# A change to a kernel

A Trainium2 kernel in raw Bass. Each change is traced through the code before it is run; then its result is given, and at the end why.

## The inputs

From the reference program:

~~~python
D_MODEL = 2048
BATCH = 1
SEQ = 256
DEPTH = 1
BRANCH_W = D_MODEL // 2
N_BRANCH = 3
RW_HEAD = 64
RW_HEADS = BRANCH_W // RW_HEAD
RW_DECAY_RANK = 64
RW_AAA_RANK = 64
RW_LN_EPS = 64e-5
RW_COLS = 4 * BRANCH_W + RW_DECAY_RANK + RW_AAA_RANK
SSD_HEAD = 64
SSD_HEADS = BRANCH_W // SSD_HEAD
SSD_GROUPS = 4
SSD_STATE = 128
SSD_CONV = 4
SSD_CHUNK = 128
SSD_XBC = BRANCH_W + 2 * SSD_GROUPS * SSD_STATE
SSD_COLS = BRANCH_W + SSD_XBC + SSD_HEADS
SSD_NORM_EPS = 1e-5
SC_CONV = 3
SC_COLS = 4 * BRANCH_W
GATE_COLS = N_BRANCH * D_MODEL
IN_COLS = RW_COLS + SSD_COLS + SC_COLS + GATE_COLS
NORM_EPS = 1e-6
kernel_name = "hybrid_rwkv7_mamba2_shortconv_gated_merge"
_drawn_inputs = setup_inputs
def setup_inputs(seed: int = 0) -> dict:
    key = jax.random.key(seed)
    ks = jax.random.split(key, 24)
    f32 = jnp.float32
    nrm = lambda k, shape, s: jax.random.normal(k, shape, f32) * s
    dt0 = jnp.exp(jax.random.uniform(ks[14], (DEPTH, SSD_HEADS), f32) * (np.log(0.1) - np.log(0.001)) + np.log(0.001))
    return {
        'x': nrm(ks[0], (BATCH, SEQ, D_MODEL), 1.0),
        'norm_w': 1.0 + nrm(ks[1], (DEPTH, D_MODEL), 0.05),
        'w_in': nrm(ks[2], (DEPTH, D_MODEL, IN_COLS), D_MODEL ** -0.5),
        'rw_mu': jax.random.uniform(ks[3], (DEPTH, RW_COLS), f32),
        'rw_w0': jax.random.uniform(ks[4], (DEPTH, BRANCH_W), f32, -6.0, 1.0),
        'rw_w2': nrm(ks[5], (DEPTH, RW_DECAY_RANK, BRANCH_W), 0.5 * RW_DECAY_RANK ** -0.5),
        'rw_a0': nrm(ks[6], (DEPTH, BRANCH_W), 0.5),
        'rw_a2': nrm(ks[7], (DEPTH, RW_AAA_RANK, BRANCH_W), 0.5 * RW_AAA_RANK ** -0.5),
        'rw_kk': 0.85 + nrm(ks[8], (DEPTH, BRANCH_W), 0.05),
        'rw_ka': 1.0 + nrm(ks[9], (DEPTH, BRANCH_W), 0.05),
        'rw_rk': nrm(ks[10], (DEPTH, RW_HEADS, RW_HEAD), 0.1),
        'rw_ln_w': 1.0 + nrm(ks[11], (DEPTH, BRANCH_W), 0.05),
        'rw_ln_b': nrm(ks[12], (DEPTH, BRANCH_W), 0.01),
        'ssd_conv_w': nrm(ks[13], (DEPTH, SSD_CONV, SSD_XBC), SSD_CONV ** -0.5),
        'ssd_conv_b': nrm(ks[15], (DEPTH, SSD_XBC), 0.01),
        'ssd_dt_bias': dt0 + jnp.log(-jnp.expm1(-dt0)),
        'ssd_a_log': jnp.log(jax.random.uniform(ks[16], (DEPTH, SSD_HEADS), f32, 1.0, 16.0)),
        'ssd_d': 1.0 + nrm(ks[17], (DEPTH, SSD_HEADS), 0.1),
        'ssd_norm_w': 1.0 + nrm(ks[18], (DEPTH, BRANCH_W), 0.05),
        'sc_conv_w': nrm(ks[19], (DEPTH, SC_CONV, BRANCH_W), SC_CONV ** -0.5),
        'w_branch': nrm(ks[20], (DEPTH, N_BRANCH, BRANCH_W, D_MODEL), BRANCH_W ** -0.5),
        'w_out': nrm(ks[21], (DEPTH, D_MODEL, D_MODEL), D_MODEL ** -0.5),
        'final_norm_w': 1.0 + nrm(ks[22], (D_MODEL,), 0.05),
    }
def setup_inputs(seed=0):
    import zlib
    import numpy as np
    out = dict(_drawn_inputs(seed))
    spreads = {}
    factors = {'rw_w2': 8.0,
     'rw_kk': 28.144,
     'rw_ka': 4.437,
     'rw_ln_w': 5.436,
     'rw_ln_b': 41.175,
     'ssd_conv_b': 8.0,
     'ssd_d': 2.846,
     'ssd_norm_w': 3.939}
    for name, (base, spread) in spreads.items():
        noise = np.random.default_rng([zlib.crc32(name.encode()), seed]).standard_normal(out[name].shape)
        drawn = base * np.exp(spread * noise) if base else spread * noise
        out[name] = __import__('jax').numpy.asarray(drawn.astype(out[name].dtype))
    for name, factor in factors.items():
        out[name] = (out[name] * factor).astype(out[name].dtype)
    return out
~~~

## The kernel

This version passes the check below. Parts that the changes do not touch are left out, as marked.

~~~python
from contextlib import ExitStack
import numpy as np
import concourse.bass as bass
from concourse import mybir
F32 = mybir.dt.float32
F32R = mybir.dt.float32r
ALU = mybir.AluOpType
ACT = mybir.ActivationFunctionType
AX = mybir.AxisListType
P = 128
D = 2048
T = 256
W = 1024
KT = D // P
CT = W // P
NG, NS = 4, 128
RW0 = 0
RANKS = 4 * W
SSD0 = RANKS + 128
DT0 = SSD0 + 2 * W + 2 * NG * NS
SC0 = DT0 + 16
GATE0 = SC0 + 4 * W
EXP_M_HALF = float(np.exp(-0.5))
RING = 4
KC = 4
CW = 256
OW = 512
OUT_BANK = (2, 0, 2, 0)
X_BANK = (4, 5, 6, 7, 0, 1)
BLK = 16
CL = 64
NC = T // CL
CPB = P // CL
MU, W0, A0, KK, KA, RK, LNW, LNB, NW, SNW = 0, 33, 41, 49, 57, 65, 73, 81, 89, 105
ROWS0 = 113
CVW, CVB, SCW = 128, 192, 208
ROWS1 = 104
PRE_STRIPS = 7
PRE = PRE_STRIPS * 4
ITER = 20
LAST = 12
MAIN_END = PRE + 7 * ITER + LAST
GATES = 12
GATE_Q = 8
GATE_END = MAIN_END + 3 * 4 * GATES
CHUNKS = GATE_END + 8 * 4
PRE_TILES = 2 * PRE_STRIPS
ITER_TILES = 10
LAST_TILES = 6
MAIN_TILES = PRE_TILES + 7 * ITER_TILES + LAST_TILES
SLOTS = 2 * ITER
AHEAD = 2
ORDER = (1, 0, 2, 3)
V_P1 = 18
V_ST = V_P1 + 6
V_XT = V_ST + 1
V_VAR = V_ST + NC
def build_program(nc, x, norm_w, w_in, rw_mu, rw_w0, rw_w2, rw_a0, rw_a2, rw_kk, rw_ka, rw_rk, rw_ln_w, rw_ln_b,
                  ssd_conv_w, ssd_conv_b, ssd_dt_bias, ssd_a_log, ssd_d, ssd_norm_w, sc_conv_w, w_branch, w_out,
                  final_norm_w, out):
    ctx = ExitStack()
    with ctx:
        def sb(name, shape, dt=F32):
            return ctx.enter_context(nc.sbuf_tensor(name, shape, dt))
        def sem(name):
            return ctx.enter_context(nc.semaphore(name))
# ... lines 67 to 84 left out
        def lot(a, n=1):
            return lots[:, a, :] if n == 1 else lots[:, a:a + n, :]
        def flat(a, n):
            return lots[:, a:a + n, :].rearrange("p a t -> p (a t)")
# ... lines 89 to 96 left out
        ksq, nrm, rin, bon = (lot(n) for n in range(13, 17))
# ... lines 98 to 100 left out
        tanhs = lot(19, 2)
# ... lines 102 to 144 left out
        head1 = sb("head1", [P, P])
# ... lines 146 to 150 left out
        lorat = sb("lorat", [P, 2, P])
        lr = sb("lr", [P, T])
# ... lines 153 to 170 left out
        acs_d = nc.dram_tensor("acs_rows", (CT, 2 * T), F32, kind="Internal").ap()
        ps = ctx.enter_context(nc.psum_tensor("ps", [P, 8, 512], F32))
        A, B, C, E = (ps[:, n, :] for n in range(4, 8))
        def side(n):
            return slice(64 * n, 64 * n + 64)
        def quad(n):
            return slice(32 * n, 32 * n + 32)
        def block_at(copy, i, *function):
            return copy(t64[quad(i), :, 32 * (i % 2):32 * (i % 2) + 32].rearrange("p (e b) n -> p e b n", e=2),
                        ps[quad(i), 4:6, 0:64].rearrange("p e (b n) -> p e b n", b=2), *function)
        BANKS = (0, 2, 0, 0, 2)
# ... lines 182 to 215 left out
            def slot_free(c):
                sp.wait_ge(lo_done, c - (RING - 1))
            def strip(c, cols, widths=(P, P), first=False, quarters=range(4)):
                for q in quarters:
                    if not first:
                        slot_free(c + q)
                    for at, c0, w in ((0, cols[0], widths[0]), (P, cols[1], widths[1])):
                        src = w_in[0, q * KC * P:(q + 1) * KC * P, bass.ds(c0, w)].rearrange("(k p) c -> p k c", p=P)
                        sp.dma_start(raw[:, q, :, at:at + w], src).then_inc(raw_in[q], 16)
            def block_chunk(c, slot, src):
                slot_free(c)
                for k in (1, 0):
                    sp.dma_start(raw_o[:, slot, k, :], src(k)).then_inc(raw_in[slot], 16)
            def load_lora(j):
                sp.dma_start(lorat[0:64, 0, :], rw_w2[0, :, bass.ds(j * P, P)]).then_inc(lora_in, 16)
                sp.dma_start(lorat[64:128, 1, :], rw_a2[0, :, bass.ds(j * P, P)]).then_inc(lora_in, 16)
# ... lines 232 to 241 left out
            def load_acs(j):
                sp.dma_start(acb[:].rearrange("p e t -> p (e t)"), acs_d[bass.ds(j, 1), :].broadcast_to([P, 2 * T])
                             ).then_inc(s["acb_in"], 16)
            def main(j, last):
                c = PRE + j * ITER
                strip(c, (SSD0 + W + j * P, SSD0 + j * P))
                strip(c + 4, (SC0 + j * P, SC0 + W + j * P))
                cols = (SC0 + 2 * W + j * P, SC0 + 3 * W + j * P)
                strip(c + 8, cols, quarters=range(0, 1))
                sp.wait_ge(s["ad_ok"], j + 1)
                for q in range(4):
                    sp.dma_start(sol_n[8 * q:8 * q + 8, :, :], ad[:, q, :]).then_inc(s["n_in"], 16)
                strip(c + 8, cols, quarters=range(1, 4))
                if not last:
                    cols = (W + (j + 1) * P, (j + 1) * P)
                    strip(c + 12, cols, quarters=range(0, 1))
                sp.wait_ge(s["sol_tr"], j + 1)
                for q in range(2):
                    sp.dma_start(tb[:, q, :, :], sol_2[8 * q:8 * q + 8, :, :, :]).then_inc(s["t_in"], 16)
                if not last:
                    strip(c + 12, cols, quarters=range(1, 4))
                    sp.wait_ge(s["lora_mm"], j + 1)
                    load_lora(j + 1)
                    sp.wait_ge(s["seg_ok"], j + 1)
                    load_acs(j + 1)
                    strip(c + 16, (2 * W + (j + 1) * P, 3 * W + (j + 1) * P))
# ... lines 268 to 275 left out
                        def src(k):
                            if y < GATE_Q:
                                return w_in[0, (2 * y + k) * P:(2 * y + k + 1) * P, bass.ds(i * OW + (GATE0 + br * D), OW)]
                            kt = 2 * (y - GATE_Q) + k
                            return w_branch[0, br, kt * P:(kt + 1) * P, bass.ds(i * OW, OW)]
# ... lines 281 to 289 left out
            def store(b, lo, hi):
                sp.dma_start(out[0, b * P:(b + 1) * P, lo:hi], z[:, b, lo:hi]).then_inc(s["stored"], 16)
# ... lines 292 to 305 left out
        def _(pool):
# ... lines 307 to 337 left out
            def kk_unit(j):
                pool.wait_ge(s["kk_ok"], j + 1)
                pool.wait_ge(s["kk_rin"], j + 1)
                gp.tensor_tensor(kh, kk, krin, ALU.mult).then_inc(s["kh_ok"], 1)
            def main(j, last):
                pool.wait_ge(s["kh_ok"], j + 1)
                pool.wait_ge(s["sig_wa"], j + 1)
                gp.tensor_tensor(bv, kh, sga[:, 1, :], ALU.mult).then_inc(s["bv_ok"], 1)
                pool.wait_ge(tile_out, j * ITER_TILES + PRE_TILES + 6)
                gp.tensor_tensor(scx[:, 2:2 + T], scb[:, 1, :], scb[:, 2, :], ALU.mult).then_inc(s["sc_cx"], 1)
                if not last:
                    kk_unit(j + 1)
# ... lines 350 to 357 left out
            for j in range(CT):
                last = gp.tensor_tensor(sqs[:, j, :], o[:, 1, j, :], o[:, 1, j, :], ALU.mult)
            last.then_inc(s["sq_ok"], 1)
            pool.wait_ge(s["sq_ok"], 1)
            gp.tensor_tensor(sqs[:, 0:8:2, :], sqs[:, 0:8:2, :], sqs[:, 1:8:2, :], ALU.add).then_inc(s["sq_ok"], 1)
        @block.scalar
        def _(act):
# ... lines 365 to 372 left out
            act.wait_ge(s["x_sq"], 1)
            sc.activation(rowst[:, 2:3], rowst[:, 0:1], ACT.Sqrt, scale=1.0 / D, bias=eps3[:, 0:1]).then_inc(s["x_rt"], 1)
            for h in range(2):
                act.wait_ge(first_x_in[1 + h], 16)
# ... lines 377 to 382 left out
            act.wait_ge(s["x_sq"], 4)
            sc.activation(rowst[:, 3:4], rowst[:, 8:9], ACT.Sqrt, scale=1.0 / D, bias=rowst[:, 9:10]).then_inc(s["x_rt"], 1)
            def split_hi(c, slot, use, width=CW, first=False):
                act.wait_ge(raw_in[slot], use * 32)
                if not first:
                    act.wait_ge(chunk_used, c - (RING - 1))
                sc.activation(whi[:, slot, :, 0:width], raw[:, slot, :, 0:width], ACT.Copy).then_inc(hi_done, 1)
# ... lines 390 to 393 left out
            act.wait_ge(s["prm_ok"], 1)
            def low(strip, t, bank, dst):
                if t == 0:
                    act.wait_ge(tile_done, strip + 1)
                else:
                    act.wait_ge(chunk_used, strip * 4 + 4)
                sc.activation(dst, ps[:, bank + t, T:2 * T], ACT.Copy).then_inc(low_out, 1)
            def first_tap(ch, src, dst):
                sc.activation(dst, src[:, 0:T], ACT.Identity, scale=prm[:, bass.ds(ch + CVW, 1)],
                              bias=prm[:, bass.ds(ch + CVB, 1)]).then_inc(s["tap_ok"], 1)
            def low_shift(a, t, bank, strip):
                low(strip, t, bank, pq[:, ORDER[2 * a + t], 1:1 + T])
            def kept(j, w):
                act.wait_ge(tile_out, PRE_TILES + j * ITER_TILES - 3 + ORDER[w])
                sc.activation(qq[:, w, :], pq[:, w, 1:1 + T], ACT.Copy, scale=omm[:, bass.ds(j + w * CT, 1)]
                              ).then_inc(s["qq_ok"], 1)
            for k in range(KT):
                act.wait_ge(s["x_tr"], k + 1)
                sc.activation(hhi[:, k, :], ps[:, X_BANK[k % 6], 0:T], ACT.Copy,
                              scale=prm[:, NW + k:NW + k + 1]).then_inc(s["h_hi"], 1)
                if k in (3, 7, 11):
                    split_hi(1 + k // 4, 1 + k // 4, 1, P + 16, first=True)
            act.wait_ge(s["prm_d"], 1)
            def kk_scale(j):
                act.wait_ge(s["shifted"], j * 4 + 1)
                sc.activation(ksq, sh[:, 1, :], ACT.Square, scale=prm[:, bass.ds(j + KK, 1)]).then_inc(s["kk_sq"], 1)
                sc.activation(kk, sh[:, 1, :], ACT.Copy, scale=prm[:, bass.ds(j + KK, 1)]).then_inc(s["kk_ok"], 1)
            def kk_root(j):
                act.wait_ge(s["kk_max"], j + 1)
                sc.activation(knrm, ksq, ACT.Sqrt).then_inc(s["kk_rt"], 1)
            def half_logits(j):
                act.wait_ge(s["lora_mm"], j + 1)
                sc.activation(tanhs[:, 0, :], A[:, 0:T], ACT.Tanh, scale=0.5, bias=halfb[:, bass.ds(j, 1)])
                sc.activation(tanhs[:, 1, :], C[:, 0:T], ACT.Tanh, scale=0.5,
                              bias=halfb[:, bass.ds(j + CT, 1)]).then_inc(s["tanh_wa"], 1)
                act.wait_ge(s["tanh_wa"], j + 1)
                sc.activation(sga, tanhs, ACT.Identity, scale=0.5, bias=eps3[:, 3:4]).then_inc(s["sig_wa"], 1)
            for c in range(PRE):
                n = c + AHEAD
                if c == 6:
                    act.dma_start(dsk[:], ssd_d.broadcast_to([P, 2 * CT])).then_inc(dsk_in, 16)
                if c == 27:
                    act.wait_ge(s["acs_st"], 16)
# ... lines 437 to 447 left out
                if c == 4:
# ... lines 449 to 453 left out
                    act.wait_ge(tile_out, 1)
                    sc.activation(qq[:, 0, :], pq[:, 0, 1:1 + T], ACT.Copy, scale=omm[:, 32:33]).then_inc(s["qq_ok"], 1)
                if c % 4 == 0 and 8 <= c <= 20:
                    for t in range(2):
# ... lines 458 to 467 left out
                    for t in range(2):
                        m = 2 * (c // 4 - 2) + t
                        act.wait_ge(s["bc_s"], 3 * m + 3)
                        sc.activation((cvt, cvt2)[t], (cv, cv2)[t], ACT.Tanh, scale=0.5).then_inc(s["bc_th"], 1)
                if c == 24:
                    for t in range(2):
# ... lines 474 to 476 left out
                if c == 23:
                    act.wait_ge(s["ranks_sh"], 1)
                    sc.activation(lr[0:64, :], lshift[0:64, :], ACT.Tanh)
                    sc.activation(lr[64:128, :], lshift[64:128, :], ACT.Copy).then_inc(s["lr_ok"], 1)
                    act.wait_ge(s["dt_v"], 1)
                    sc.activation(dts[:, 2, :], dts[:, 1, :], ACT.Exp, scale=-1.0).then_inc(s["dt_e"], 1)
                    sc.activation(dtc[:, 2:3], dtc[:, 1:2], ACT.Exp).then_inc(s["dt_ae"], 1)
                    act.wait_ge(s["dt_v"], 2)
# ... lines 485 to 488 left out
            def gate_split(n, i, y):
                base = MAIN_END + n * 4 * GATES
                split_hi(base + i * GATES + y, (base + y) % RING, (base + y) // RING + 1 + i * (GATES // RING))
            def sigmoids(n, i, first=False):
                if first:
                    act.wait_ge(tile_out, MAIN_TILES)
                for b in range(2):
                    g = 8 * n + i * 2 + b
                    if b == 0:
                        act.wait_ge(tile_done, i + (4 * n + MAIN_TILES // 2 + 1))
                    else:
                        act.wait_ge(chunk_used, i * GATES + (MAIN_END + n * 4 * GATES + GATE_Q))
                    if not first:
                        act.wait_ge(s["gy_ok"], g - 1)
                    sc.activation(sgt[:, b, :], ps[:, 2 + b, :], ACT.Sigmoid).then_inc(tile_out, 1)
            def main(j, last):
# ... lines 505 to 508 left out
                def split(c):
                    split_hi(base + c, c % RING, PRE // RING + j * (ITER // RING) + c // RING + 1)
                for t in range(2 * (LAST + GATES) if last else SLOTS):
# ... lines 512 to 543 left out
                        def by_head(src):
                            return src.rearrange("p e (b n) -> p e b n", b=2)
# ... lines 546 to 551 left out
                    if t == 17:
                        act.wait_ge(tile_out, nt + 2)
                        sc.activation(zp[:, 1, :], zp[:, 0, :], ACT.Tanh, scale=0.5).then_inc(s["halved"], 1)
                    if t == 10:
                        act.wait_ge(s["acb_in"], j * 16 + 16)
# ... lines 557 to 562 left out
                        act.wait_ge(s["seg_ok"], j + 1)
                        sc.activation(seg, seg, ACT.Exp, scale=-1.0).then_inc(s["seg_e"], 1)
                    if t == V_XT + 1:
                        act.wait_ge(s["x_tr2"], j + 1)
                        sc.activation(xst.rearrange("p b n -> p (b n)"), E[:, 0:T], ACT.Copy,
                                      scale=0.5).then_inc(s["xst_ok"], 1)
                    if t == 16:
                        low(strip0 + 1, 0, BANKS[1], scb[:, 0, :])
# ... lines 571 to 593 left out
                    if t == V_P1 + 4:
                        act.wait_ge(s["x_s"], j * 3 + 3)
                        sc.activation(cvt, cv, ACT.Tanh, scale=0.5).then_inc(s["halved"], 1)
                    if t == V_P1 + 4:
                        act.wait_ge(s["uw_mm"], j + 1)
# ... lines 599 to 606 left out
                    if t == 24:
                        act.wait_ge(tile_out, nt + 6)
                        sc.activation(scc, scb[:, 3, :], ACT.Tanh, scale=0.5).then_inc(s["halved"], 1)
                        if t // 2 < nchunks:
                            split(t // 2 + AHEAD)
# ... lines 612 to 616 left out
                        for e in range(2):
                            h = slice(64 * e, 64 * e + 64)
                            op = sc.activation(yc[h, :].rearrange("p (c n) -> p c n", c=NC),
                                               B[h, :].rearrange("p (c x) -> p c x", c=NC)[:, :, h], ACT.Copy)
                        op.then_inc(s["yc_ok"], 1)
                        act.wait_ge(s["yc_ok"], j + 1)
                        sc.activation(ysq, yc, ACT.Square).then_inc(s["ysq_ok"], 1)
                    if t == V_VAR + 1:
                        act.wait_ge(s["var_mm"], j + 1)
                        sc.activation(nrm[:, 0:P], C[:, 0:P], ACT.Sqrt, scale=1.0 / 64, bias=eps3[:, 1:2])
                        for e in range(2):
                            op = sc.activation(nrm[side(e), P:T], B[side(1 - e), P:T], ACT.Sqrt, scale=1.0 / 64,
                                               bias=eps3[side(e), 1:2])
                        op.then_inc(s["var_rt"], 1)
                    if t == 31 and not last:
                        low_shift(0, 0, BANKS[3], strip0 + 3)
                        kept(j + 1, 1)
                    if t == 32 and not last:
                        kk_scale(j + 1)
                        low_shift(0, 1, BANKS[3], strip0 + 3)
                    if t == 33 and not last:
                        kept(j + 1, 0)
                    if t == 35 and not last:
                        kk_root(j + 1)
                        half_logits(j + 1)
            with act.Fori(0, CT - 1) as j:
                main(j, False)
            main(CT - 1, True)
            def split_merged(i):
                act.wait_ge(s["mt"], i + 1)
                src = ps[:, 4 + 2 * (i % 2):6 + 2 * (i % 2), :].rearrange("p a (k t) -> p (a k) t", k=2)
                sc.activation(hhi[:, 4 * i:4 * i + 4, :], src, ACT.Copy).then_inc(s["m_hi"], 1)
            for n in range(3):
                if n > 0:
# ... lines 651 to 676 left out
            def outs(i, tail):
                for y in range(AHEAD + 1, 8 if tail else 8 + AHEAD + 1):
                    if i == 0 and y == 5:
                        split_merged(3)
                    split_hi(GATE_END + i * 8 + y, y % RING, GATE_END // RING + 1 + i * 2 + y // RING)
                for b in range(1 if tail else 2):
                    act.wait_ge(s["out_ok"], i * 2 + (b + 1))
                    sc.activation(sqd[:, b, :], xtok[:, b, bass.ds(i * OW, OW)], ACT.Square,
                                  accum_out=rowst[:, bass.ds(i + (8 + 4 * b), 1)]).then_inc(s["f_sq"], 1)
# ... lines 686 to 689 left out
            def row_root(b):
                act.wait_ge(s["f_sum"], b + 1)
                sc.activation(rowst[:, 2 + b:3 + b], rowst[:, b:b + 1], ACT.Sqrt, scale=1.0 / D, bias=eps3[:, 0:1]
                              ).then_inc(s["f_act"], 1)
                act.wait_ge(s["f_rs"], b + 1)
            row_root(0)
            act.wait_ge(s["z_ok"], 7)
            sc.activation(z[:, 0, 1024:D], z[:, 0, 1024:D], ACT.Copy, scale=rowst[:, 4:5]).then_inc(s["f_hi"], 1)
            act.wait_ge(s["out_ok"], 8)
            sc.activation(sqd[:, 1, :], xtok[:, 1, 3 * OW:4 * OW], ACT.Square, accum_out=rowst[:, 15:16]).then_inc(s["f_sq"], 1)
            row_root(1)
            act.wait_ge(s["z_ok"], 8)
            for q in (2, 3):
                part = z[:, 1, q * OW:(q + 1) * OW]
                sc.activation(part, part, ACT.Copy, scale=rowst[:, 5:6]).then_inc(s["f_hi"], 1)
            act.wait_ge(s["f_hi"], 3)
            act.dma_start(out[0, P:2 * P, 3 * OW:D], z[:, 1, 3 * OW:D]).then_inc(s["stored"], 16)
        @block.vector
        def _(dve):
# ... lines 709 to 711 left out
            def token_scale(b):
                dve.wait_ge(s["x_rt"], b + 1)
                v.reciprocal(rowst[:, 4 + b:5 + b], rowst[:, 2 + b:3 + b]).then_inc(s["x_rs"], 1)
                dve.wait_ge(s["x_rs"], b + 1)
                ts(rdiag[:, b, :], ident[:], rowst[:, 4 + b:5 + b], None, ALU.mult).then_inc(s["x_n"], 1)
            dve.wait_ge(s["const_z"], 2)
            token_scale(0)
# ... lines 719 to 733 left out
            def split_lo(c, slot, width=CW):
                dve.wait_ge(hi_done, c + 1)
                tt(wlo[:, slot, :, 0:width], raw[:, slot, :, 0:width], whi[:, slot, :, 0:width].bitcast(F32),
                   ALU.subtract).then_inc(lo_done, 1)
            def fold(n, bank, dst, rows=P, half=None):
                dve.wait_ge(low_out, n + 1)
                tt(dst, ps[0:rows, bank, 0:T], dst if half is None else half, ALU.add).then_inc(tile_out, 1)
            def fold_shift(j, w, bank):
                fold(PRE_TILES + j * ITER_TILES - 4 + ORDER[w], bank, pq[:, w, 1:1 + T])
            def conv(done, at, ch, src, dst):
                for k in range(1, 4):
                    if k > 1:
                        dve.wait_ge(done, at + k - 1)
                    stt(dst, src[:, k:k + T], prm[:, bass.ds(ch + (CVW + 16 * k), 1)], dst, ALU.mult, ALU.add).then_inc(done, 1)
            split_lo(0, 0, P + 16)
# ... lines 749 to 756 left out
            ts(omm[:], prm[:, MU:MU + 33], -1.0, 1.0, ALU.mult, ALU.add)
            ts(halfb[:], prm[:, W0:W0 + 16], 0.5, None, ALU.mult).then_inc(s["prm_d"], 1)
            def shift(j, w):
                dve.wait_ge(s["qq_ok"], j * 4 + 2 + ORDER[w])
                stt(sh[:, w, :], pq[:, w, 0:T], prm[:, bass.ds(j + (MU + w * CT), 1)], qq[:, w, :], ALU.mult, ALU.add
                    ).then_inc(s["shifted"], 1)
            def kk_floor(j, bank):
                dve.wait_ge(s["kk_mm"], j + 1)
                ts(ksq[:, 0:P], B[:, 0:P], 1e-24, None, ALU.max)
                for e in range(2):
                    op = ts(ksq[side(e), P:T], ps[side(1 - e), bank, T:T + P], 1e-24, None, ALU.max)
                op.then_inc(s["kk_max"], 1)
            def kk_recip(j):
                dve.wait_ge(s["kk_rt"], j + 1)
                v.reciprocal(krin, knrm).then_inc(s["kk_rin"], 1)
            def decays(j):
                dve.wait_ge(s["sig_wa"], j + 1)
                v.tensor_tensor_scan(ls, restart[:], sga[:, 0, :], 0.0, ALU.mult, ALU.add).then_inc(s["cum"], 1)
            for c in range(PRE):
                n = c + AHEAD
# ... lines 777 to 779 left out
                if c == 27:
                    dve.wait_ge(s["lora_mm"], 1)
                    kk_floor(0, 6)
                    kk_recip(0)
# ... lines 784 to 786 left out
                if c == 4:
# ... lines 788 to 792 left out
                    dve.wait_ge(tile_out, 2)
                    stt(dts[:, 1, :], dts[:, 0, :], -1.0, dts[:, 0, :], ALU.mult, ALU.max).then_inc(s["dt_v"], 1)
                if c % 4 == 0 and 8 <= c <= 20:
                    for t in range(2):
# ... lines 797 to 817 left out
                if c == 23:
                    dve.wait_ge(s["dt_e"], 1)
                    ts(dts[:, 3, :], dts[:, 2, :], 1.0, None, ALU.add).then_inc(s["dt_v"], 1)
                    dve.wait_ge(s["dt_v"], 2)
                    stt(dts[:, 1, :], dts[:, 3, :], -1.0, dts[:, 2, :], ALU.add, ALU.subtract).then_inc(s["dt_v"], 1)
# ... lines 823 to 829 left out
                    dve.wait_ge(s["dt_v"], 6)
                    stt(dts[:, 5, :], dts[:, 0, :], 0.0, dts[:, 1, :], ALU.max, ALU.add).then_inc(s["dt_v"], 1)
                    dve.wait_ge(s["dt_v"], 7)
                    dve.wait_ge(s["dt_ae"], 1)
                    ts(dts[:, 3, :], dts[:, 5, :], dtc[:, 2:3], -1.0, ALU.mult, ALU.mult).then_inc(s["dt_v"], 1)
                    dve.wait_ge(s["dt_v"], 8)
                    v.tensor_tensor_scan(acs[:], ones[0:16, 0:1].broadcast_to([16, T]), dts[:, 3, :], 0.0,
                                         ALU.mult, ALU.add).then_inc(s["acs_ok"], 1)
            def gate_split(n, i, y):
                base = MAIN_END + n * 4 * GATES
                split_lo(base + i * GATES + y, (base + y) % RING)
# ... lines 841 to 855 left out
            def main(j, last):
# ... lines 857 to 859 left out
                def col(at):
                    return prm[:, bass.ds(j + at, 1)]
                def scores():
                    both = ps[:, 4:6, :].rearrange("p e (b a t) -> p e b a t", b=2, a=4)
                    dve.wait_ge(s["score_mm"], j + 1)
                    tt(adt[:].rearrange("p (b e) t -> p e b t", b=2), both[:, :, :, 2, :],
                       m16c[:].unsqueeze(1).unsqueeze(1).broadcast_to([P, 2, 2, CL]), ALU.mult).then_inc(s["adt_ok"], 1)
                    dve.wait_ge(s["adt_ok"], j + 1)
                    v.tensor_reduce(ad[:], adt[:].rearrange("p q (b u) -> p q u b", u=BLK), AX.X, ALU.add
                                    ).then_inc(s["ad_ok"], 1)
                    for e in range(2):
                        tt(s4[:, e:4:2, :], ps[:, 4 + e, :].rearrange("p (b n) -> p b n", b=2),
                           mask64[:].rearrange("p a t -> p (a t)").unsqueeze(1).broadcast_to([P, 2, 4 * CL]), ALU.mult
                           ).then_inc(s["score_ok"], 1)
                def solve_step(k):
                    r = 7 - k
                    prod = sol_m[:, 0:2 * k * k].rearrange("p (h t i) -> p h t i", h=2, i=k)
                    n = sol_n8[:, :, 17 * r + 1:17 * r + 1 + k]
                    x = sol_t8[:, :, 33 * (r + 1):33 * (r + 1) + 32 * k].rearrange("p h (i t) -> p h t i", t=32)[:, :, 0:k, :]
                    if k > 1:
                        dve.wait_ge(s["sol_r"], j * 9 + k - 1)
                    tt(prod, n.unsqueeze(2).broadcast_to([32, 2, k, k]), x, ALU.mult).then_inc(s["sol_p"], 1)
                    dve.wait_ge(s["sol_p"], j * 9 + k)
                    v.tensor_reduce(sol_t8[:, :, 33 * r + 1:33 * r + 1 + k], prod, AX.X, ALU.add).then_inc(s["sol_r"], 1)
                def solve_corner(k):
                    a, b = slice(0, 8), slice(8, 16)
                    prod = sol_m[:, 0:512].rearrange("p (r t i) -> p r t i", r=8, i=8)
                    left, right, dst = ((sol_n[:, a, b], sol_t[:, b, b], sol_w[:]) if k == 8 else
                                        (sol_t[:, a, a], sol_w[:], sol_t[:, a, b]))
                    dve.wait_ge(s["sol_r"], j * 9 + k - 1)
                    tt(prod, left.unsqueeze(2).broadcast_to([32, 8, 8, 8]),
                       right.rearrange("p i t -> p t i").unsqueeze(1).broadcast_to([32, 8, 8, 8]), ALU.mult
                       ).then_inc(s["sol_p"], 1)
                    dve.wait_ge(s["sol_p"], j * 9 + k)
                    v.tensor_reduce(dst, prod, AX.X, ALU.add).then_inc(s["sol_r"], 1)
                def seg_times(e, b):
                    r = slice(0, T) if b == 0 else slice(T, 384)
                    return stt(seg[:, e, r].unsqueeze(1), seg[:, e, r].unsqueeze(1),
                               dat[:, 1, b, bass.ds(2 * j + e, 1)],
                               scm[:, bass.ds(j // 2, 1), r], ALU.mult, ALU.mult)
                for t in range(2 * (LAST + GATES) if last else SLOTS):
# ... lines 901 to 912 left out
                        def by_chunk(src):
                            return src.rearrange("p (b c t) -> p b c t", b=2, c=CPB)
# ... lines 915 to 1036 left out
                    if t == V_VAR + 1:
                        dve.wait_ge(s["yb_mm"], j + 1)
                        dve.wait_ge(s["sc_f"], j + 1)
                        stt(cv, xs2, dskh[:, bass.ds(j, 1)], E[:, T:2 * T], ALU.mult, ALU.add).then_inc(s["ob_d"], 1)
                        dve.wait_ge(s["ob_d"], j + 1)
                        dve.wait_ge(s["z2_ok"], j + 1)
                        stt(o[:, 1, bass.ds(j, 1), :], cv.unsqueeze(1), 0.5, zp[:, 1:2, :], ALU.mult, ALU.mult
                            ).then_inc(s["ob_ok"], 1)
                    if t == 31 and not last:
                        fold_shift(j + 1, 1, BANKS[3])
                    if t == 31:
                        dve.wait_ge(s["oc_hi"], j + 1)
                        tt(olo[:, bass.ds(j, 1), :], scf.unsqueeze(1), ohi[:, bass.ds(j, 1), :].bitcast(F32),
                           ALU.subtract).then_inc(s["oc_ok"], 1)
                    if t == 31 and not last:
                        shift(j + 1, 1)
                    if t == 32 and not last:
                        fold_shift(j + 1, 0, BANKS[3] + 1)
                    if t == 32:
                        dve.wait_ge(s["var_rt"], j + 1)
                        v.reciprocal(rin, nrm).then_inc(s["ln_v"], 1)
                    if t == 33 and not last:
                        shift(j + 1, 0)
                        kk_floor(j + 1, 7)
                    if t == 34:
                        dve.wait_ge(s["ln_v"], j * 3 + 1)
                        tt(yo, yc, rin, ALU.mult).then_inc(s["ln_v"], 1)
                        dve.wait_ge(s["ln_v"], j * 3 + 2)
                        dve.wait_ge(s["bon_b"], j + 1)
                        stt(yo, yo, col(LNW), bon, ALU.mult, ALU.add).then_inc(s["ln_v"], 1)
                        dve.wait_ge(s["ln_v"], j * 3 + 3)
                        stt(o[:, 0, bass.ds(j, 1), :], yo.unsqueeze(1), 0.5, s2g.unsqueeze(1), ALU.mult, ALU.mult
                            ).then_inc(s["oa_ok"], 1)
                    if t == 35 and not last:
# ... lines 1071 to 1076 left out
            def split_merged(i):
                r = slice(4 * i, 4 * i + 4)
                dve.wait_ge(s["m_hi"], i + 1)
                src = ps[:, 4 + 2 * (i % 2):6 + 2 * (i % 2), :].rearrange("p a (k t) -> p (a k) t", k=2)
                tt(hlo[:, r, :], src, hhi[:, r, :].bitcast(F32), ALU.subtract).then_inc(s["m_lo"], 1)
# ... lines 1082 to 1112 left out
            def outs(i, tail):
# ... lines 1114 to 1118 left out
                def residual(b):
                    if b == 0:
                        dve.wait_ge(s["out_mm"], i + 1)
                    else:
                        dve.wait_ge(chunk_used, i * 8 + (GATE_END + 8))
                    tt(xtok[:, b, cols], ps[:, OUT_BANK[i] + b, :], xtok[:, b, cols], ALU.add).then_inc(s["out_ok"], 1)
                def weighted(b):
                    dve.wait_ge(s["out_ok"], i * 2 + (b + 1))
                    tt(z[:, b, cols], xtok[:, b, cols], fnw[:, cols], ALU.mult).then_inc(s["z_ok"], 1)
                def row_scale(b):
                    dve.wait_ge(s["f_sq"], 7 + b)
                    v.tensor_reduce(rowst[:, b:b + 1], rowst[:, 8 + 4 * b:12 + 4 * b], AX.X, ALU.add).then_inc(s["f_sum"], 1)
                    dve.wait_ge(s["f_act"], b + 1)
                    v.reciprocal(rowst[:, 4 + b:5 + b], rowst[:, 2 + b:3 + b]).then_inc(s["f_rs"], 1)
                    dve.wait_ge(s["f_rs"], b + 1)
                def scaled(b, q):
                    part = z[:, b, q * OW:(q + 1) * OW]
                    ts(part, part, rowst[:, 4 + b:5 + b], None, ALU.mult).then_inc(s["f_ok"], 1)
                if not tail:
                    residual(0)
# ... lines 1139 to 1157 left out
        def _(pe):
# ... lines 1159 to 1163 left out
            def x_tile(k, b):
                return mm(ps[:, X_BANK[k % 6], b * P:(b + 1) * P], xtok[:, b, k * P:(k + 1) * P], rdiag[:, b, :],
                          start=True, stop=True)
# ... lines 1167 to 1175 left out
            pe.wait_ge(s["prm_ok"], 1)
            def triple(bank, rows, wcol, slot, k, kt, first, last, ready=lambda: None):
                mm(ps[0:rows, bank, :], whi[:, slot, k, wcol], hx[:, kt].rearrange("p a t -> p (a t)"), start=first, stop=False,
                   skip_group_check=True)
                ready()
                return mm(ps[0:rows, bank, 0:T], wlo[:, slot, k, wcol], hhi[:, kt, :], start=False, stop=last,
                          skip_group_check=True)
            def half_chunk(c, slot, q, t, bank, ready=lambda: None):
                if t == 0:
                    pe.wait_ge(lo_done, c + 1)
                for k in range(KC):
                    kt = q * KC + k
                    op = triple(bank + t, P, slice(t * P, t * P + P), slot, k, kt, kt == 0, kt == 4 * KC - 1,
                                ready if k == KC - 1 else lambda: None)
                if q == 3 and t == 0:
                    op.then_inc(tile_done, 1)
                if t == 1:
                    op.then_inc(chunk_used, 1)
            def norm_and_logits(j, bank):
                for h in range(2):
                    for e in range(2):
                        op = mm(ps[side(e ^ h), bank if h else 5, h * T:h * T + P], head1[side(e), side(e)],
                                ksq[side(e), h * P:h * P + P], start=True, stop=True)
                op.then_inc(s["kk_mm"], 1)
                pe.wait_ge(lora_in, j * 32 + 32)
                mm(A[:, 0:T], lorat[0:64, 0, :], lr[0:64, :], start=True, stop=True)
                mm(C[:, 0:T], lorat[64:128, 1, :], lr[64:128, :], start=True, stop=True).then_inc(s["lora_mm"], 1)
            for c in range(PRE):
                strip, q = c // 4, c % 4
                if strip == 0:
                    pe.wait_ge(lo_done, c + 1)
                    for k in range(KC):
                        kt = c * KC + k
                        pe.wait_ge(s["h_lo"], kt + 1)
                        for t, width in ((0, P), (1, 16)):
                            op = triple(2 + t, width, slice(t * P, t * P + width), c, k, kt, kt == 0, kt == KT - 1)
# ... lines 1212 to 1270 left out
            def merged_by_channel(i):
                pe.wait_ge(s["mg_ok"], 8 + 2 * i + 2)
                if i >= 2:
                    pe.wait_ge(s["m_lo"], i - 1)
                for k in range(4):
                    for b in range(2):
                        op = tr(ps[:, 4 + 2 * (i % 2) + k // 2, (k % 2) * T + b * P:(k % 2) * T + b * P + P],
                                merged[:, b, (4 * i + k) * P:(4 * i + k + 1) * P], ident[:])
                op.then_inc(s["mt"], 1)
            def main(j, last):
# ... lines 1281 to 1283 left out
                def scores():
                    for b in range(2):
                        for m, src in ((0, kd), (1, bd)):
                            for e in range(2):
                                r = side(e)
                                for c in range(CPB):
                                    u = slice(CL * c, CL * c + CL)
                                    at = b * T + m * P
                                    op = mm(ps[u, 4 + e, at:at + P].rearrange("p (w t) -> p w t", w=2),
                                            src[r, b * P + CL * c:b * P + CL * c + CL], kr[r, b, :, u], start=True, stop=True)
                    op.then_inc(s["score_mm"], 1)
                def ready_behind(t):
                    if t == V_P1:
                        pe.wait_ge(s["rk_ok"], j + 1)
                        pe.wait_ge(s["kdbd_ok"], j + 1)
                        pe.wait_ge(s["vt_ok"], j + 1)
                        pe.wait_ge(s["score_ok"], j * 2 + 2)
                        pe.wait_ge(s["tx_ok"], j + 1)
                    if t == V_VAR:
                        pe.wait_ge(s["ysq_ok"], j + 1)
                    if t == 33 and not last:
                        pe.wait_ge(s["kk_sq"], j + 2)
                        pe.wait_ge(s["var_rt"], j + 1)
                        pe.wait_ge(s["ob_d"], j + 1)
                    if t == V_P1 + 1:
                        pe.wait_ge(s["p1_ok"], j + 1)
                    if t == V_P1 + 2:
                        pe.wait_ge(s["t1_ok"], j + 1)
                        pe.wait_ge(s["xv_ok"], j + 1)
                    if t == V_P1 + 3:
                        pe.wait_ge(s["g_ok"], j + 1)
                        pe.wait_ge(s["t64_ok"], j * 2 + 2)
                    if t == V_P1 + 4:
                        pe.wait_ge(s["h_ok"], j + 1)
                    if t == V_P1 + 5:
                        pe.wait_ge(s["uw_ok"], j + 1)
                        pe.wait_ge(s["bon_ok"], j + 1)
                def outputs(q):
                    for c in range(CPB):
                        for f in range(2):
                            mm(ps[side(f), 4 + c, q * 64:q * 64 + 64], uw[side(c), 2 * (q % 2) + q // 2, side(f)],
                               s4[side(c), q, 3 * CL:4 * CL], start=q == 0, stop=False, skip_group_check=True)
                def transition(b, bank, col):
                    for e in range(2):
                        for c in range(CPB):
                            for f in range(2):
                                mm(ps[side(f), bank + c, col + e * 64:col + e * 64 + 64], uw[side(c), 2 * e + b, side(f)],
                                   kdbd[side(c), b, 1, side(e)], start=b == 0 and e == 0, stop=False, skip_group_check=True)
                    for e in range(2):
                        for c in range(CPB):
                            op = mm(ps[side(1 - e), bank + c, col + e * 64:col + e * 64 + 64], vt[side(c), b, e, :],
                                    kdbd[side(c), b, 0, side(e)], start=False, stop=True, skip_group_check=True)
                    return op
                for t in range(2 * (LAST + GATES) if last else SLOTS):
                    if last and t // 2 >= LAST:
                        gate_half(0, 0, t // 2 - LAST, t % 2, first=True)
                    else:
                        c, a = t // 2, t // 8
                        if t % 8 < 2:
                            pe.wait_ge(tile_out, free[a] + t % 2)
                        half_chunk(base + c, c % RING, c % 4, t % 2, BANKS[a], lambda: ready_behind(t))
                    if t == 33 and not last:
                        norm_and_logits(j + 1, 7)
                    if t == 4:
                        pe.wait_ge(s["prod_ok"], j + 1)
                        pe.wait_ge(s["shifted"], j * 4 + 3)
                        for b in range(2):
                            tr(ps[:, 6 + b, 0:P], kd[:, b * P:(b + 1) * P], ident[:])
                            tr(ps[:, 6 + b, P:2 * P], bd[:, b * P:(b + 1) * P], ident[:])
                        scores()
                        for b in range(2):
                            for w, right in enumerate((centre, ident)):
# ... lines 1356 to 1430 left out
                    if V_ST <= t < V_ST + NC - 1:
                        c = t - V_ST + 1
                        b = c // CPB
                        pe.wait_ge(s["state_ok"], j * (NC - 1) + c)
                        if c == 1:
                            pe.wait_ge(s["yz_ok"], j + 1)
# ... lines 1437 to 1450 left out
                        pe.wait_ge(s["nm_ok"], j * 2 + 2)
                        for b in range(2):
                            op = tr(E[:, b * P:b * P + P], xs2[:, b * P:b * P + P], ident[:])
                        op.then_inc(s["x_tr2"], 1)
                    if t == V_VAR:
                        if last:
                            pe.wait_ge(s["ysq_ok"], j + 1)
                        for h in range(2):
                            for e in range(2):
                                op = mm(ps[side(e ^ h), 6 - h, h * P:h * P + P], head1[side(e), side(e)],
                                        ysq[side(e), h * P:h * P + P], start=True, stop=True)
                        op.then_inc(s["var_mm"], 1)
                        pe.wait_ge(s["xst_ok"], j + 1)
                        pe.wait_ge(s["seg_g"], j + 1)
                        for e in range(2):
                            h = slice(64 * e, 64 * e + 64)
                            mm(E[h, T:2 * T], xst[:, 0, h], seg[:, e, 0:T], start=True, stop=False, skip_group_check=True)
                            op = mm(E[h, T + P:2 * T], xst[:, 1, h], seg[:, e, T:384], start=False, stop=True,
                                    skip_group_check=True)
                        op.then_inc(s["yb_mm"], 1)
            with pe.Fori(0, CT - 1) as j:
                main(j, False)
            main(CT - 1, True)
            for n in range(3):
                def gates(i, tail=False, group_norm=False):
                    for y in range(GATES):
                        for b in range(2):
                            gate_half(n, i, y, b)
                        if tail and y < 2:
                            merged_by_channel(y)
                        if group_norm and y == 1:
                            pe.wait_ge(s["sq_ok"], 2)
                            for g in range(4):
                                mm(ps[:, 4 + g, 0:T], ones[:], sqs[:, 2 * g, :], start=True, stop=True).then_inc(s["gn_mm"], 1)
                    if tail:
                        merged_by_channel(2)
# ... lines 1487 to 1522 left out
NAMES = ["x", "norm_w", "w_in", "rw_mu", "rw_w0", "rw_w2", "rw_a0", "rw_a2", "rw_kk", "rw_ka", "rw_rk", "rw_ln_w",
         "rw_ln_b", "ssd_conv_w", "ssd_conv_b", "ssd_dt_bias", "ssd_a_log", "ssd_d", "ssd_norm_w", "sc_conv_w",
         "w_branch", "w_out", "final_norm_w"]
def kernel(**inputs):
# ... lines 1527 to 1530 left out
    for name in NAMES:
        a = np.ascontiguousarray(inputs[name])
        arrays[f"in_{name}"] = a
        args.append(nc.dram_tensor(f"in_{name}", a.shape, mybir.dt.from_np(a.dtype), kind="ExternalInput").ap())
    args.append(nc.dram_tensor("out_y", (1, T, D), F32, kind="ExternalOutput").ap())
# ... lines 1536 to 1539 left out
~~~

## The check

Each version is built for the chip and then run in the instruction-level simulator with its race detector on. The run must end, and the outputs must be finite and agree with the reference within bounds. A version can fail by a data race, a semaphore race, a deadlock, NaN or inf, wrong values, a read of memory that it has not written, or a refusal by the build. The simulator fills memory that was never written with NaN and refuses most reads of bytes that still belong to an earlier tile.

## Change 1, to the kernel above

~~~diff
--- before.py
+++ after.py
@@ -54,7 +54,7 @@
 V_P1 = 18
 V_ST = V_P1 + 6
 V_XT = V_ST + 1
-V_VAR = V_ST + NC
+V_VAR = 33
 def build_program(nc, x, norm_w, w_in, rw_mu, rw_w0, rw_w2, rw_a0, rw_a2, rw_kk, rw_ka, rw_rk, rw_ln_w, rw_ln_b,
                   ssd_conv_w, ssd_conv_b, ssd_dt_bias, ssd_a_log, ssd_d, ssd_norm_w, sc_conv_w, w_branch, w_out,
                   final_norm_w, out):
@@ -424,7 +424,7 @@
             def half_logits(j):
                 act.wait_ge(s["lora_mm"], j + 1)
                 sc.activation(tanhs[:, 0, :], A[:, 0:T], ACT.Tanh, scale=0.5, bias=halfb[:, bass.ds(j, 1)])
-                sc.activation(tanhs[:, 1, :], C[:, 0:T], ACT.Tanh, scale=0.5,
+                sc.activation(tanhs[:, 1, :], C[:, T:2 * T], ACT.Tanh, scale=0.5,
                               bias=halfb[:, bass.ds(j + CT, 1)]).then_inc(s["tanh_wa"], 1)
                 act.wait_ge(s["tanh_wa"], j + 1)
                 sc.activation(sga, tanhs, ACT.Identity, scale=0.5, bias=eps3[:, 3:4]).then_inc(s["sig_wa"], 1)
@@ -625,7 +625,7 @@
                         act.wait_ge(s["var_mm"], j + 1)
                         sc.activation(nrm[:, 0:P], C[:, 0:P], ACT.Sqrt, scale=1.0 / 64, bias=eps3[:, 1:2])
                         for e in range(2):
-                            op = sc.activation(nrm[side(e), P:T], B[side(1 - e), P:T], ACT.Sqrt, scale=1.0 / 64,
+                            op = sc.activation(nrm[side(e), P:T], A[side(1 - e), T:T + P], ACT.Sqrt, scale=1.0 / 64,
                                                bias=eps3[side(e), 1:2])
                         op.then_inc(s["var_rt"], 1)
                     if t == 31 and not last:
@@ -764,7 +764,7 @@
                 dve.wait_ge(s["kk_mm"], j + 1)
                 ts(ksq[:, 0:P], B[:, 0:P], 1e-24, None, ALU.max)
                 for e in range(2):
-                    op = ts(ksq[side(e), P:T], ps[side(1 - e), bank, T:T + P], 1e-24, None, ALU.max)
+                    op = ts(ksq[side(e), P:T], ps[side(1 - e), bank, 0:P], 1e-24, None, ALU.max)
                 op.then_inc(s["kk_max"], 1)
             def kk_recip(j):
                 dve.wait_ge(s["kk_rt"], j + 1)
@@ -1052,13 +1052,13 @@
                         shift(j + 1, 1)
                     if t == 32 and not last:
                         fold_shift(j + 1, 0, BANKS[3] + 1)
-                    if t == 32:
+                    if t == V_VAR + 3:
                         dve.wait_ge(s["var_rt"], j + 1)
                         v.reciprocal(rin, nrm).then_inc(s["ln_v"], 1)
                     if t == 33 and not last:
                         shift(j + 1, 0)
                         kk_floor(j + 1, 7)
-                    if t == 34:
+                    if t == V_VAR + 4:
                         dve.wait_ge(s["ln_v"], j * 3 + 1)
                         tt(yo, yc, rin, ALU.mult).then_inc(s["ln_v"], 1)
                         dve.wait_ge(s["ln_v"], j * 3 + 2)
@@ -1191,15 +1191,15 @@
                     op.then_inc(tile_done, 1)
                 if t == 1:
                     op.then_inc(chunk_used, 1)
-            def norm_and_logits(j, bank):
+            def norm_and_logits(j, at):
                 for h in range(2):
                     for e in range(2):
-                        op = mm(ps[side(e ^ h), bank if h else 5, h * T:h * T + P], head1[side(e), side(e)],
+                        op = mm(ps[side(e ^ h), at if h else 5, 0:P], head1[side(e), side(e)],
                                 ksq[side(e), h * P:h * P + P], start=True, stop=True)
                 op.then_inc(s["kk_mm"], 1)
                 pe.wait_ge(lora_in, j * 32 + 32)
                 mm(A[:, 0:T], lorat[0:64, 0, :], lr[0:64, :], start=True, stop=True)
-                mm(C[:, 0:T], lorat[64:128, 1, :], lr[64:128, :], start=True, stop=True).then_inc(s["lora_mm"], 1)
+                mm(C[:, T:2 * T], lorat[64:128, 1, :], lr[64:128, :], start=True, stop=True).then_inc(s["lora_mm"], 1)
             for c in range(PRE):
                 strip, q = c // 4, c % 4
                 if strip == 0:
@@ -1301,10 +1301,8 @@
                         pe.wait_ge(s["tx_ok"], j + 1)
                     if t == V_VAR:
                         pe.wait_ge(s["ysq_ok"], j + 1)
-                    if t == 33 and not last:
+                    if t == V_VAR and not last:
                         pe.wait_ge(s["kk_sq"], j + 2)
-                        pe.wait_ge(s["var_rt"], j + 1)
-                        pe.wait_ge(s["ob_d"], j + 1)
                     if t == V_P1 + 1:
                         pe.wait_ge(s["p1_ok"], j + 1)
                     if t == V_P1 + 2:
@@ -1342,8 +1340,6 @@
                         if t % 8 < 2:
                             pe.wait_ge(tile_out, free[a] + t % 2)
                         half_chunk(base + c, c % RING, c % 4, t % 2, BANKS[a], lambda: ready_behind(t))
-                    if t == 33 and not last:
-                        norm_and_logits(j + 1, 7)
                     if t == 4:
                         pe.wait_ge(s["prod_ok"], j + 1)
                         pe.wait_ge(s["shifted"], j * 4 + 3)
@@ -1457,7 +1453,7 @@
                             pe.wait_ge(s["ysq_ok"], j + 1)
                         for h in range(2):
                             for e in range(2):
-                                op = mm(ps[side(e ^ h), 6 - h, h * P:h * P + P], head1[side(e), side(e)],
+                                op = mm(ps[side(e ^ h), 4 if h else 6, h * T:h * T + P], head1[side(e), side(e)],
                                         ysq[side(e), h * P:h * P + P], start=True, stop=True)
                         op.then_inc(s["var_mm"], 1)
                         pe.wait_ge(s["xst_ok"], j + 1)
@@ -1468,6 +1464,8 @@
                             op = mm(E[h, T + P:2 * T], xst[:, 1, h], seg[:, e, T:384], start=False, stop=True,
                                     skip_group_check=True)
                         op.then_inc(s["yb_mm"], 1)
+                        if not last:
+                            norm_and_logits(j + 1, 7)
             with pe.Fori(0, CT - 1) as j:
                 main(j, False)
             main(CT - 1, True)
~~~

### Trace

1. The diff, hunk by hunk.
- Constants: `V_VAR` goes from V_ST + NC = 28 to 33.
- ACT `half_logits`: the second tanh reads C (bank 6) at columns 256:512, formerly 0:256.
- ACT variance root: the second half reads A (bank 4) at columns 256:384, formerly B (bank 5) at 128:256. The first half still reads `C[:, 0:P]`.
- DVE `kk_floor`: the second half reads columns 0:128 of `bank`, formerly 256:384.
- DVE: the reciprocal of `nrm` moves from slot 32 to 36, and the `yo` chain from 34 to 37.
- PE `norm_and_logits`: the h=1 output goes to columns 0:128 of bank `at`, and the second logit goes to `C[:, T:2 * T]`.
- PE `ready_behind`: slot 33 keeps `kk_sq` and loses the waits on `var_rt` and `ob_d`.
- PE slot loop: `norm_and_logits(j + 1, 7)` leaves its old place and follows the `yb_mm` block at slot 33.
- PE variance matmul, h=1: bank 4, columns 256:384, formerly bank 5, columns 128:256.

2. Do the trip counts still reach the new slots? A normal `main` has SLOTS = 40 slots. ACT and DVE use `V_VAR + 1` = 34, and DVE uses 36 and 37. The last trip has 2 * (12 + 12) = 48 slots. All slots are reached. In the last trip `if last: pe.wait_ge(s["ysq_ok"], j + 1)` still precedes the variance matmuls.

3. Do writer and reader addresses agree? Variance h=0 writes bank 6, columns 0:128, read by `C[:, 0:P]`. Variance h=1, for side e, writes partitions `side(e ^ 1)` of bank 4 at 256:384, read by `A[side(1 - e), T:T + P]`. Norm h=0 writes bank 5 at 0:128, read by `B[:, 0:P]`. Norm h=1 writes bank 7 at 0:128, read by `ps[side(1 - e), bank, 0:P]` with bank 7. The second logit matches at 256:512. In the preamble `kk_floor(0, 6)` reads bank 6 at 0:128. Its matching PE call is left out, but `at` would have to be 6, and then `C[:, T:2 * T]` would not overwrite those columns. The addresses agree.

4. Does the later placement make a cycle? At slot 33 PE waits for `ysq_ok`, made by ACT just before the old variance slot, and for `kk_sq` j + 2, made by ACT at slot 32 in `kk_scale(j + 1)`. That needs `shifted` from DVE `shift(j + 1, 1)` at slot 31. `xst_ok` comes from ACT slot 26. The line raising `seg_g` is left out. DVE blocks in `kk_floor(j + 1, 7)` at slot 33 until `kk_mm`, which needs none of DVE's slot-34 work. ACT's variance roots in slot 34 wait for `var_mm`, raised earlier. No cycle appears in the printed lines.

5. Bank 7: may DVE's read of `E[:, T:2 * T]` meet PE's new write of bank 7, columns 0:128, now that `ob_d` is gone? DVE in slot 33 executes `dve.wait_ge(s["kk_mm"], j + 1)` with argument j + 1, a target of j + 2. The increment sits on the last norm matmul, and the Trainium skill's TensorE page says matmuls complete in program order. The E read is issued at slot 34, after that wait. PE's following writes go to banks 4 and 6, then bank 2. The `kk_mm` wait closes this for j < 7, and the last trip has no norm.

6. Banks 4 and 6: what orders ACT's variance roots against the logit matmuls? Take j = 0, slot 33. PE issues four variance matmuls into banks 6 and 4, and the last raises `var_mm` to 1. PE then waits for `xst_ok` ≥ 1 and `seg_g` ≥ 1, issues the E matmuls, then the four norm matmuls into banks 5 and 7. It waits for `lora_in` ≥ 64, then issues `mm(A[:, 0:T], ...)` into bank 4 and `mm(C[:, T:2 * T], ...)` into bank 6.

ACT at slot 34 passes `act.wait_ge(s["var_mm"], j + 1)` and reads `C[:, 0:P]` in bank 6, then `A[side(1 - e), T:T + P]` in bank 4 twice, and raises `var_rt`. The deleted `pe.wait_ge(s["var_rt"], j + 1)` was the line that held PE behind those reads.

7. Is there another edge from ACT's reads to PE? The `xst_ok` increment is earlier in ACT's queue, at slot 26. The `kk_sq` increment is at slot 32. `lora_in` 64 depends on `s["lora_mm"]` ≥ 1, from the previous logits. `seg_g` has a hidden producer; its matmul operand `seg` does not depend on the variance. None of these printed waits follows ACT's slot-34 reads.

8. Is there an edge the other way, from the logits to ACT before slot 34? ACT's `split(19)` waits for `chunk_used` base + 16, which is reached at PE slot 31. `kept(j + 1, 0)` at slot 33 waits for the fold of slot 32. `half_logits` waits for `lora_mm`, but at slot 35, after the variance reads. Neither direction is ordered.

9. The bytes are disjoint: in bank 4, 0:256 against 256:384; in bank 6, 256:512 against 0:128. Does that suffice? The Trainium skill's PSUM page says a TensorE write and a ScalarE read of one bank and quadrant at the same time collide even at disjoint columns, and the guard must be by bank and quadrant. The logit matmuls write all 128 partitions and the root reads cover all four quadrants, so the quadrants do not separate them. This is an unordered pair on two banks in each of the seven loop trips.

10. Remaining place: `nrm`. ACT writes `knrm` at slot 35 while DVE reads `nrm` at slot 36. Where `knrm` lives is left out, so no finding rests on it. DVE's chain at 37 stays in order through its `ln_v` waits.

11. Weighing: values and addresses agree, and no wait lacks its increment. The fault met first is in trip j = 0, slot 33: PE's logit writes to banks 4 and 6 against ACT's variance-root reads, with `var_rt` no longer waited for by PE. Actual overlap in time depends on the schedule, but the missing order is certain. The forecast is a race reported as a PSUM bank conflict.

Verdict before the run: it fails with a data race (chance of passing: 12 in 100).

### Result

The version failed with a data race.

~~~text
PsumBankConflict: PSUM bank conflict (core 0): Activation READ(ps) and the earlier PE WRITE(ps) both use PSUM bank 6, partitions 0-31, and nothing orders them: the earlier instruction is PE instruction #962 and engine Activation is only synchronized with PE instructions through #952.
Prior Instruction I-5154 :  PE Matmult out=[dt.float32@ps_set+3328:[[4096, 128], [1, 256]]] in=[dt.float32@lr_set+16384:[[256, 64], [1, 256]], dt.float32@lorat_set+16512:[[256, 64], [1, 128]]] start_tensor_calc=True stop_tensor_calc=True tile_size=(64, 128) tile_position=(64, 0)  update:S[lora_mm]++1
Current Instruction I-1786 : ACT Activation wait:S[var_mm]>=R[Activation_tmp_1463] out=[dt.float32@lots_set+3584:[[11264, 128], [1, 128]]] in=[dt.float32@ps_set+3072:[[4096, 128], [1, 128]], dt.float32@eps3_set+1:[[4, 128], [1, 1]], 0.015625, 0] func=ActivationFunctionType.Sqrt 
~~~

## Trying a fix

Steps 6 to 9 found this. PE #962 is the second logit matmul: `ps` offset 3328 is bank 6, column 256. The ACT root reads 3072, column 0, after `var_mm` on #952. PE needs `var_rt` before either logit; waiting inside `norm_and_logits` also covers bank 4 and leaves the norm matmuls free.

~~~diff
--- before.py
+++ after.py
@@ -1199,4 +1199,5 @@
                 op.then_inc(s["kk_mm"], 1)
                 pe.wait_ge(lora_in, j * 32 + 32)
+                pe.wait_ge(s["var_rt"], j)
                 mm(A[:, 0:T], lorat[0:64, 0, :], lr[0:64, :], start=True, stop=True)
                 mm(C[:, T:2 * T], lorat[64:128, 1, :], lr[64:128, :], start=True, stop=True).then_inc(s["lora_mm"], 1)
~~~

The loop passes j + 1, so PE awaits this trip's roots before writing banks 4 and 6. A preamble call with 0 would pass at once. ACT's roots need only `var_mm`, already raised, and earlier work that does not need the new logits, so no cycle appears. The norm writes stay behind `kk_mm` for DVE. The main risk is left-out aliasing: `knrm`, `krin` or an operand of the delayed `yo` chain may share storage. Passing is still more likely. Chance of passing: 77 in 100.

The patched version failed with a data race.

~~~text
RaceCondition: Single-core race (core 0)
WRITE(lots) without proper synchronization with prior op READ(lots) which is DVE instruction #230, but this WRITE is only synchronized with DVE instructions through #228.
Prior Instruction I-3235 : DVE TensorScalarPtr out=[dt.float32@lots_set+10240:[[11264, 128], [1, 256]]] in=[dt.float32@lots_set+4864:[[11264, 128], [1, 256]], dt.float32@dskh_set:R[DVE_tmp_3236][[8, 128], [1, 1]], dt.float32@ps_set+3840:[[4096, 128], [1, 256]]] op0=AluOpType.mult reverse0=False op1=AluOpType.add reverse1=False apply_transpose=False is_tensor_scalar_addr=False is_scalar_tensor_tensor=True is_tensor_tensor_scan=False negate_second_output=False  update:S[ob_d]++1
[cut]
~~~

### A second try, on top of the first

The first fault is gone: PE now awaits `var_rt`. Another, which it hid, shows. The message is cut before the writer, but its reader is DVE #230, `stt(cv, xs2, ...)`, raising `ob_d`. Its input offset 4864 is 19 * 256, so `xs2` occupies lot 19, the first lot of `tanhs = lot(19, 2)`. The writer is thus likely ACT's first tanh in `half_logits(j + 1)`, slot 35. It waits for `lora_mm`; the logits formerly waited for `ob_d`, which change 1 deleted from `ready_behind`. DVE's `kk_max` comes in slot 33, before the read in slot 34, so `kk_root` does not cover it. Step 5 replaced `ob_d` only for bank 7. A repair must put ACT's write behind `ob_d`. `half_logits` is the place, since PE's writes do not need that order.

~~~diff
--- before.py
+++ after.py
@@ -424,4 +424,5 @@
             def half_logits(j):
                 act.wait_ge(s["lora_mm"], j + 1)
+                act.wait_ge(s["ob_d"], j)
                 sc.activation(tanhs[:, 0, :], A[:, 0:T], ACT.Tanh, scale=0.5, bias=halfb[:, bass.ds(j, 1)])
                 sc.activation(tanhs[:, 1, :], C[:, T:2 * T], ACT.Tanh, scale=0.5,
~~~

In the loop the argument is j + 1, so ACT waits for this trip's `ob_d`; a preamble call with 0 passes. DVE's slot 34 needs `kk_mm`, `yb_mm`, `sc_f` and `z2_ok`, likely all independent of ACT's slot 35, so no deadlock is expected. The remaining risk is the delayed DVE work in slots 36 and 37: if `knrm` or `krin` shares a lot with `nrm` or `rin`, another race or wrong values would follow. Chance of passing: 72 in 100.

The patched version passed the check.

The run confirms both waits together. The first was also run alone and met the second fault; the second was never run alone. The patched version was not run on a chip. The patch cures both faults and keeps the moved slots and columns. It gives up letting PE issue the logit matmuls while ACT still reads the variance. The message that would name the writer of lot 19 is cut; that it is ACT's first tanh is inferred from `tanhs = lot(19, 2)`, and the passing run agrees with it. The preamble argument 0 rests on left-out lines. The first try says that the norm writes stay behind `kk_mm`: it is DVE's read of bank 7 that stays behind it, since the last norm matmul raises it. The forecast's feared sharing with `knrm` or `krin` did not show.

## Why change 1 failed

The deciding rule stands in the Trainium skill's PSUM page: TensorE and ScalarE on one bank and quadrant at the same time collide even at disjoint columns. The deleted `pe.wait_ge(s["var_rt"], j + 1)` had held PE behind ACT's reads. On a chip this risks PSUM_COLLISION and wrong reads whenever the accesses overlap in time, so it is not only a checker objection.

The second fault is a write after a read on shared SBUF bytes. Two engines need a semaphore between them there. The deleted PE wait on `ob_d` had supplied it through `lora_mm`: PE issued the logits after DVE's read of `xs2`, and ACT's tanh followed the logits.

The trace in hindsight. Steps 6 to 9 decided the first fault. Recounted: V_VAR 28 to 33, `lora_in` 64, `kk_mm` target j + 2 and seven loop trips all hold.

Step 5 tested the deleted `ob_d` wait for bank 7 only, never for the buffers `half_logits` writes, and so missed the second fault.

Step 4's cycle check and step 7 left `seg_g`'s producer open. Step 4's slot for `ysq_ok` rests on a left-out condition. The passing run shows no cycle in the patched version. Step 7's doubt is settled: in the failing run PE's logit matmul came before ACT's read, so no wait held it behind that read. The message's bound at #952 is the other direction, from PE to ACT, and bears out step 8.

To carry over. When a change removes a PE wait on another engine's PSUM reads and moves matmuls next to them, look for an order between every pair sharing a bank and quadrant, disjoint columns included. Trace also what else the removed wait ordered through later semaphores.
